# A change to a kernel

A Trainium2 kernel in raw Bass. Each change is traced through the code before it is run; then its result is given, and at the end why.

## The inputs

From the reference program:

~~~python
D_MODEL = 1024
BATCH = 1
SEQ = 256
DEPTH = 2
EPS = 1e-6
HG_HEADS = 4
HG_HEAD_DIM = 128
HG_DIM = HG_HEADS * HG_HEAD_DIM
GLA_HEADS = 4
GLA_DK = 64
GLA_DV = 128
GLA_KDIM = GLA_HEADS * GLA_DK
GLA_VDIM = GLA_HEADS * GLA_DV
GLA_RANK = 16
GLA_TAU = 16.0
LA_CHUNK = 64
NSA_HEADS = 8
NSA_KV_GROUPS = 2
NSA_REP = NSA_HEADS // NSA_KV_GROUPS
NSA_DH = 64
NSA_DIM = NSA_HEADS * NSA_DH
NSA_KV_DIM = NSA_KV_GROUPS * NSA_DH
CMP_STRIDE = 16
CMP_BLK = 2 * CMP_STRIDE
CMP_HID = 128
SLC_BLK = 64
N_SEL = 16
WIN = 512
Q_BLOCK = 128
ROPE_THETA = 500000.0
ROT_DIM = NSA_DH // 4
N_BRANCH = 3
FF_DIM = ((8 * D_MODEL // 3 + 255) // 256) * 256
IN_SPLITS = (HG_DIM, HG_DIM, HG_DIM, HG_DIM,
             GLA_KDIM, GLA_KDIM, GLA_VDIM, GLA_RANK, GLA_VDIM,
             NSA_DIM, NSA_KV_DIM, NSA_KV_DIM, NSA_KV_DIM, NSA_KV_DIM, NSA_KV_DIM, NSA_KV_DIM,
             3 * NSA_HEADS,
             N_BRANCH * D_MODEL)
IN_COLS = sum(IN_SPLITS)
CHUNK = 64
N_ODD = DEPTH // 2
def setup_inputs(seed=0):
    out = dict(first_inputs(seed))
    for name, value in second_inputs(seed + 1).items():
        if name != "x":
            out[name + "_2"] = value
    return out
def setup_inputs(seed=0):
    import zlib
    import numpy as np
    out = dict(_drawn_inputs(seed))
    spreads = {}
    factors = {'hg_lb': 2.908,
     'hg_norm_g': 4.204,
     'gla_norm_g': 3.474,
     'cmp_pos_k': 22.271,
     'pool_scale_2': 3.583,
     'rel_bias_2': 4.864,
     'ssm_conv_b_2': 5.849,
     'ssm_D_2': 3.702,
     'ssm_norm_w_2': 3.419,
     'moe_b_group_2': 17.644,
     'moe_b_expert_2': 22.626,
     'cmp_pos_v': 2.886,
     'norm2_g': 3.132}
    for name, (base, spread) in spreads.items():
        noise = np.random.default_rng([zlib.crc32(name.encode()), seed]).standard_normal(out[name].shape)
        drawn = base * np.exp(spread * noise) if base else spread * noise
        out[name] = __import__('jax').numpy.asarray(drawn.astype(out[name].dtype))
    for name, factor in factors.items():
        out[name] = (out[name] * factor).astype(out[name].dtype)
    return out
~~~

## The kernel

This version passes the check below. Parts that the changes do not touch are left out, as marked.

~~~python
from contextlib import ExitStack
import numpy as np
import concourse.bass as bass
from concourse import mybir
ALU = mybir.AluOpType
ACT = mybir.ActivationFunctionType
F32 = mybir.dt.float32
U32 = mybir.dt.uint32
AX_X = mybir.AxisListType.X
P = 128
T = 256
TT = T // P
D = 1024
KD = D // P
DEPTH = 2
# ... lines 16 to 18 left out
BLOCKS = 8
UNIT = BLOCKS * P
RING = 4
BANK = 512
HG_H, HG_D = 4, 128
GLA_H, GLA_DK, GLA_DV, GLA_RANK = 4, 64, 128, 16
GLA_TAU = 16.0
NSA_H, NSA_G, NSA_DH = 8, 2, 64
CMP_STRIDE, CMP_BLK, CMP_HID = 16, 32, 128
NCMP = T // CMP_STRIDE - 1
ROT = NSA_DH // 4
# ... lines 30 to 33 left out
LEVELS = 7
CHUNK = 64
POOL_WINDOWS = (2, 4, 8, 16)
ATT_H, ATT_DH = 8, 64
# ... lines 38 to 40 left out
SSM_H, SSM_P, SSM_G, SSM_N, SSM_CONV = 32, 64, 8, 128, 4
# ... lines 42 to 45 left out
def columns(spec):
    at, out = 0, {}
# ... lines 48 to 51 left out
CONST, N_CONST = columns([
    ("ident", P), ("ones", P), ("upper", P + P), ("chunk_neg", P), ("count", 4 * 16), ("iota4", 4), ("iota8", 8),
    ("rot", P), ("cos", T), ("sin", T), ("causal_neg", 3 * P), ("cmp_neg", TT * 32), ("cmp_keep", TT * 32),
# ... lines 55 to 61 stand in the diff
])
PAR2, N_PAR2 = columns([
    ("norm1_0", KD), ("norm1_1", KD), ("norm2_0", KD), ("norm2_1", KD), ("final", KD), ("final_1", KD),
# ... lines 65 to 68 left out
IN_AT = {}
# ... lines 70 to 95 left out
def rows(v):
    return np.broadcast_to(v.reshape(1, -1), (P, v.size))
def pack(spec, total, parts, dtype=np.float32):
    out = np.zeros((P, total), dtype)
    for name, a in parts.items():
        at, n = spec[name]
# ... lines 102 to 105 left out
def bias_of(rel):
    at = np.arange(P)[:, None] - np.concatenate([np.arange(P), np.arange(2 * P) - P])[None, :]
    return rel[:, np.clip(at, -REL, REL) + REL].transpose(1, 0, 2).reshape(P, -1)
def stream_hybrid(w_in, w1k, w1v, br_hg, br_gla, br_nsa, w_out, wg, wu, wd):
    def cols(name):
        at, n = IN_AT[name]
# ... lines 112 to 114 left out
        return np.concatenate([w, w], axis=2).reshape(D, 2 * P)
# ... lines 116 to 121 left out
    for b, w in enumerate((br_hg, br_gla, br_nsa)):
        branch = feature(w)
# ... lines 124 to 144 left out
def constants():
    i = np.arange(P)
    t = np.arange(T)
    s_, t_ = i[:, None], i[None, :]
    upper = (s_ <= t_).astype(np.float32)
    ones = np.ones((P, P), np.float32)
    zeros = np.zeros((P, P), np.float32)
    rot = np.zeros((P, P), np.float32)
    half = ROT // 2
    for base in (0, NSA_DH):
# ... lines 155 to 162 left out
    for base in (0, NSA_DH):
# ... lines 164 to 172 left out
    for lv in range(LEVELS - 1):
        m = 1 << lv
        level.append((sc // (2 * m) == tc // (2 * m)) & (sc // m % 2 == 0) & (tc // m % 2 == 1))
    return pack(CONST, N_CONST, {
        "ident": np.eye(P, dtype=np.float32), "ones": ones, "upper": np.concatenate([upper, ones], 1),
        "rot": rot, "cos": c, "sin": s,
        "causal_neg": np.concatenate([causal, zeros, causal], 1),
        "chunk_neg": np.where(t_ // CHUNK <= s_ // CHUNK, 0.0, NEG).astype(np.float32),
        "cmp_neg": np.where(keep, 0.0, NEG).astype(np.float32), "cmp_keep": keep.astype(np.float32),
# ... lines 182 to 195 stand in the diff
    def one(self):
        self.n += 1
        return 1
class InOrder:
    def __init__(self, eng, count):
        self.eng, self.count = eng, count
    def __call__(self, ins):
        ins.then_inc(self.count.sem, self.count.one())
        self.eng.wait_ge(self.count.sem, self.count.n)
class Ring:
    def __init__(self, dram, raw, high, low, raw_full, unit_done, high_done, split):
        self.dram, self.raw, self.high, self.low, self.raw_full = dram, raw, high, low, raw_full
        self.unit_done, self.high_done, self.split = unit_done, high_done, split
        self.place, self.loads, self.limit = 0, [0] * RING, N_UNITS
    def load(self, sp, index, slot):
        sp.dma_start(self.raw[:, slot, :], self.dram[index, :, :]).then_inc(self.raw_full[slot], 16)
# ... lines 212 to 218 left out
class Units:
    def __init__(self, ring, n):
        self.ring, self.first, self.n = ring, ring.place, n
# ... lines 222 to 233 left out
    def done(self, i):
        return self.ring.unit_done.sem, self.done0 + i + 1
# ... lines 236 to 238 left out
    def halves(self, i):
        s = (self.first + i) % RING
        return self.ring.high[:, s, :], self.ring.low[:, s, :]
    def scalar(self, act, i):
        if self.more[i]:
            s = (self.first + i) % RING
            act.wait_ge(*self.done(i))
            act.wait_ge(self.ring.raw_full[s], 16 * self.turn[i])
            self.ring.round_high(act, s).then_inc(self.ring.high_done.sem, 1)
    def vector(self, dve, i):
        if self.more[i]:
            dve.wait_ge(self.ring.high_done.sem, self.high0 + i + 1)
            self.ring.take_low(dve, (self.first + i) % RING).then_inc(self.ring.split.sem, 1)
    def sync(self, sp, which=None):
# ... lines 253 to 261 left out
class Product:
    def __init__(self, units, block0, tiles, kt, banks, token_major=False):
        self.units, self.block0, self.kt, self.banks, self.token_major = units, block0, kt, banks, token_major
        self.pairs = []
        for j in range((tiles + 1) // 2):
# ... lines 267 to 269 left out
            else:
                banks.done.n += 1
                done = (banks.done.sem, banks.done.n)
            b = banks.take()
            self.pairs.append((b, banks.reads[b] - 1, done, min(2, tiles - 2 * j)))
    def units_of(self, j):
        lo = self.block0 + 2 * j * self.kt
        hi = lo + self.pairs[j][3] * self.kt
# ... lines 278 to 280 left out
    def wait(self, eng, j):
        eng.wait_ge(*self.pairs[j][2])
# ... lines 283 to 285 left out
    def after_read(self, eng, j):
        eng.wait_ge(self.read(j), self.pairs[j][1] + 1)
    def tensor(self, pe, x, j, only=None):
        b, before, done, tiles = self.pairs[j]
        if before and not only:
            pe.wait_ge(self.banks.read[b], before)
        blk = self.block0 + 2 * j * self.kt
# ... lines 293 to 299 stand in the diff
                    i = blk // BLOCKS + k // 4
                    if m == 0 and k % 4 == 0:
                        self.units.arrived(pe, i)
                    at = k % 4 * 2 * P
                    ins = three_products(pe, self.banks.ps[:, self.banks.first + b, m * T:(m + 1) * T],
                                         (xh[:, k, m * P:(m + 1) * P], xl[:, k, m * P:(m + 1) * P]),
                                         [a[:, at:at + 2 * P] for a in self.units.halves(i)], k == 0, k == self.kt - 1)
                    if m == 1 and k % 4 == 3:
                        ins.then_inc(self.units.ring.unit_done.sem, 1)
                continue
            for k in range(self.kt):
                if blk % BLOCKS == 0 or (m == 0 and k == 0):
                    high, low = self.units.arrived(pe, blk // BLOCKS)
                at = blk % BLOCKS * P
                ins = three_products(pe, self.banks.ps[:, self.banks.first + b, m * T:(m + 1) * T], (high[:, at:at + P], low[:, at:at + P]),
                                     (xh[:, k, :], xl[:, k, :]), k == 0, k == self.kt - 1)
                if blk % BLOCKS == BLOCKS - 1:
                    ins.then_inc(self.units.ring.unit_done.sem, 1)
                elif m == tiles - 1 and k == self.kt - 1:
                    ins.then_inc(self.banks.done.sem, 1)
                blk += 1
class Banks:
    def __init__(self, ps, read, done, first, n):
        self.ps, self.read, self.done, self.first, self.n = ps, read, done, first, n
        self.reads, self.turn = [0] * n, 0
    def take(self):
        b = self.turn
# ... lines 327 to 333 stand in the diff
        counts = []
        def signal(name):
            counts.append(Count(sem(name)))
            return counts[-1]
        def sb(name, shape, scope=everywhere, dt=F32):
            return scope.enter_context(nc.sbuf_tensor(name, shape, dt))
        ps = everywhere.enter_context(nc.psum_tensor("ps", [P, 8, BANK], F32))
        raw = sb("raw", [P, RING, UNIT])
        high = sb("high", [P, RING, UNIT], dt=F32R)
# ... lines 343 to 350 left out
        sq = sb("sq", [P, KD, T])
        stat = sb("stat", [P, 4, T])
        small = sb("small", [P, 2, 8])
        lb = sb("lb", [P, DEPTH * HG_H])
# ... lines 355 to 361 stand in the diff
            return tile[:, at + lo:at + lo + (w - lo if n is None else n)]
        def P1(name):
            at, w = PAR1[name]
            return par1[:, at:at + w]
        def P2(name):
            at, w = PAR2[name]
            return par2[:, at:at + w]
        ident, ones = C("ident"), C("ones")
        ring = Ring(stream, raw, high, low, [sem(f"raw_full{i}") for i in range(RING)], signal("unit_done"),
# ... lines 371 to 377 stand in the diff
        squares, summed, variance, deviation = (signal(n) for n in ("squares", "summed", "variance", "deviation"))
        to_pe, to_pe2, to_act, to_act2, to_dve, to_dve2, c_ready = (
            signal(n) for n in ("for_tensor", "for_tensor2", "for_scalar", "for_scalar2", "for_vector",
# ... lines 381 to 388 stand in the diff
            return nc.Block()
        def tell(ins, count):
            return ins.then_inc(count.sem, count.one())
        with new_block() as block:
            @block.sync
            def _(sp):
                sp.dma_start(lb[:, :], lb_in).then_inc(loaded, 16)
# ... lines 396 to 400 left out
                sp.wait_ge(loaded, 16 * 5)
            @block.scalar
            def _(act):
                act.dma_start(xT[:, :, :], x_in).then_inc(loaded, 16)
# ... lines 405 to 416 stand in the diff
                    dve.wait_ge(ring.high_done.sem, s + 1)
                    ring.take_low(dve, s).then_inc(ring.split.sem, 1)
        ring.loads = [1] * RING
        ring.high_done.n = ring.split.n = RING
# ... lines 421 to 436 left out
        def rms_norm(gain, shift=None, out=None, width=D):
            out, halves = (sq if out is None else out), out is not xT
            with new_block() as block:
                @block.scalar
                def _(act):
# ... lines 442 to 444 left out
                    for k in range(0, KD if halves else 0, 2):
                        act.wait_ge(to_act.sem, to_act.base + k // 2 + 1)
# ... lines 447 to 466 left out
        def low_half(dve, c, x):
            dve.wait_ge(to_dve.sem, to_dve.base + c + 1)
            dve.tensor_tensor(hl[:, 2 * c:2 * c + 2, :], x[:, 2 * c:2 * c + 2, :], hh[:, 2 * c:2 * c + 2, :].bitcast(F32),
                              ALU.subtract)
        def residual_product(n_units, kt, x, gate=None, mods=None):
# ... lines 472 to 521 left out
        with new_block() as block:
            @block.vector
            def _(dve):
# ... lines 525 to 529 left out
                dve.wait_ge(to_dve.sem, to_dve.base + 1)
# ... lines 531 to 533 left out
                dve.wait_ge(to_dve.sem, to_dve.base + 2)
# ... lines 535 to 541 left out
            def _(act):
                for c in range(KD // 2):
                    square_tiles(act, c)
                act.wait_ge(to_act.sem, to_act.base + 1)
                act.activation(lbw[:, 3, :], lbw[:, 1, :], ACT.Exp)
                tell(act.activation(lbw[:, 4, :], lbw[:, 2, :], ACT.Exp), to_dve)
                act.wait_ge(to_act.sem, to_act.base + 2)
                tell(act.activation(lbw[:, 0, :], lbw[:, 5, :], ACT.Ln), to_dve)
        class Projections:
            def __init__(self):
# ... lines 552 to 559 stand in the diff
            def take(self, n):
                self.mine = range(self.mine.stop, self.mine.stop + n)
                return self.mine
            def units(self, p):
                return list(self.pairs[p][1].units_of(self.pairs[p][2]))
# ... lines 565 to 573 stand in the diff
                for i in units[:-1]:
                    self.w.scalar(act, i)
                if name in ("hq", "hog", "gog"):
                    dst = {"hq": hq, "hog": hog, "gog": gog}[name]
                    acc = prod.wait(act, j)
                    act.activation(dst[:, 2 * j:2 * j + 2, :], acc.rearrange("p (m t) -> p m t", m=2), ACT.Silu) \
                        .then_inc(prod.read(j), 1)
                self.w.scalar(act, units[-1])
# ... lines 582 to 621 left out
        def log_sigmoid_tail(act, buf, wait_for, tell_to):
            done = InOrder(act, act_step)
            if wait_for is not None:
                act.wait_ge(*wait_for)
# ... lines 626 to 631 stand in the diff
            mine = proj.take(n)
            with new_block() as block:
# ... lines 634 to 641 left out
                def _(dve):
# ... lines 643 to 646 left out
                    dve.wait_ge(to_dve.sem, to_dve.base + 1)
# ... lines 648 to 656 left out
                    dve.wait_ge(to_dve.sem, to_dve.base + 2)
# ... lines 658 to 663 left out
                def _(act):
                    log_sigmoid_tail(act, dist, (to_act.sem, to_act.base + 1), to_dve)
                    proj.scalar(act, mine[0])
                    act.wait_ge(to_act.sem, to_act.base + 2)
                    act.activation(flat(hk[:, :, :]), flat(hk[:, :, :]), ACT.Exp)
                    log_sigmoid_tail(act, dist, (to_act.sem, to_act.base + 3), to_dve)
                    for p in mine[1:]:
                        proj.scalar(act, p)
        def prepare_gla(proj, n):
            mine = proj.take(n)
            with new_block() as block:
# ... lines 675 to 690 left out
                def _(dve):
                    done = InOrder(dve, dve_step)
                    dve.wait_ge(to_dve.sem, to_dve.base + 1)
# ... lines 694 to 696 left out
                    dve.wait_ge(to_dve.sem, to_dve.base + 2)
# ... lines 698 to 702 left out
                    dve.wait_ge(to_dve2.sem, to_dve2.base + 1)
                    done(dve.scalar_tensor_tensor(flat(gg[:, :, :]), flat(gg[:, :, :]), 0.0, W[:, 2, 0:2 * T],
                                                  ALU.min, ALU.subtract))
                    dve.tensor_scalar(gg[:, :, :], gg[:, :, :], 1.0 / GLA_TAU, None, ALU.mult)
                @block.scalar
                def _(act):
# ... lines 709 to 732 stand in the diff
            def place(h, t):
# ... lines 734 to 745 stand in the diff
                    proj.sync(sp)
# ... lines 747 to 767 stand in the diff
                    def pick(step):
                        dve.wait_ge(score_done.sem, score_done.base + step + 1)
                        if step:
                            dve.wait_ge(prob_ready.sem, prob_ready.base + step)
                        for i in range(per_head):
                            to = scores[:, i * group:(i + 1) * group, :]
                            seen = ps[:, bank_of(step) + i, 0:group * CHUNK].rearrange("p (h t) -> p h t", h=group)
                            if step == 0:
                                ins = dve.tensor_tensor(to, seen, C("eye_chunk").unsqueeze(1)
                                                        .broadcast_to([P, group, CHUNK]), ALU.mult)
                            else:
                                mask = C("level", (step - 1) * CHUNK, CHUNK).bitcast(U32).unsqueeze(1) \
# ... lines 780 to 795 stand in the diff
                    for h in range(4):
                        cols = slice(h % 2 * T, (h % 2 + 1) * T)
# ... lines 798 to 804 left out
                    for p in tail[:1]:
                        proj.vector(dve, p)
# ... lines 807 to 815 stand in the diff
                    for p in tail[1:]:
# ... lines 817 to 854 stand in the diff
                        ins = act.activation(flat(sq[:, 2 * i:2 * i + 2, :]), ps[:, 4 + i, :], ACT.Square)
                    tell(ins, squares)
                    act.wait_ge(variance.sem, variance.base + 1)
                    tell(act.activation(cstat[:, 0, 0:8], cstat[:, 0, 0:8], ACT.Sqrt), deviation)
# ... lines 859 to 886 stand in the diff
                        if step >= 2:
                            pe.wait_ge(prob_ready.sem, prob_ready.base + step - 1)
                        f3 = fold[(step - 1) % 2].rearrange("p (f t) -> p f t", f=tiles)
                        for h in range(4):
                            if step == LAST:
                                i, c0 = cross_place(h)
# ... lines 893 to 895 left out
                            for t in range(TT):
                                i, c0 = place(h, t)
# ... lines 898 to 903 left out
                                for j in range(P // CHUNK):
                                    lo = j * CHUNK
# ... lines 906 to 933 stand in the diff
                        for t in range(TT):
                            ins = pe.matmul(ps[:, 6, 2 * h + t:2 * h + t + 1], sq[:, h, t * P:(t + 1) * P], ones[:, 0:1],
# ... lines 936 to 939 left out
                    pe.wait_ge(rstd_ready.sem, rstd_ready.base + 1)
# ... lines 941 to 948 left out
        def attention(block, items, q_of, k_of, add_of, weight_of, small, prob, turned, values, act_after,
# ... lines 950 to 952 left out
            def _(pe):
                def score(i):
                    if i >= 2:
                        pe.wait_ge(to_pe.sem, to_pe.base + i - 1)
# ... lines 957 to 959 left out
                def turn(i):
                    pe.wait_ge(prob_ready.sem, prob_ready.base + i + 1)
# ... lines 962 to 976 left out
            def _(dve):
                done = InOrder(dve, dve_step)
                def rows_max(i):
                    s = small[:, i % 2, :]
                    dve.wait_ge(score_done.sem, score_done.base + i + 1)
# ... lines 982 to 985 left out
                    dve.wait_ge(to_pe.sem, to_pe.n)
# ... lines 987 to 990 left out
                def normalise(i):
                    s = small[:, i % 2, :]
                    dve.wait_ge(to_dve.sem, to_dve.base + i + 1)
# ... lines 994 to 1010 left out
                def exponentials(i):
                    s = small[:, i % 2, :]
                    act.wait_ge(to_act.sem, to_act.base + i + 1)
                    for t, (lo, hi) in enumerate(parts):
                        ins = act.activation(prob[i % 2][:, lo:hi], prob[i % 2][:, lo:hi], ACT.Exp,
                                             bias=s[:, 2 + t:3 + t], accum_out=s[:, 4 + t:5 + t])
                    tell(ins, to_dve)
# ... lines 1018 to 1047 left out
            def tensor(self, pe, p):
                n, c = divmod(p, 3)
                if c < 2:
                    self.gate[n].tensor(pe, h, 0, only=c)
                else:
                    b = n // (KD // 2)
                    self.branch[n].tensor(pe, (yh[:, b, :, :], yl[:, b, :, :]), 0)
            def scalar(self, act, p):
                n, c = divmod(p, 3)
                w, i = self.units[p]
                if c == 1:
                    acc = self.gate[n].wait(act, 0)
                    if n >= 2:
                        self.branch[n - 2].after_read(act, 0)
                    act.activation(self.sig(n), acc, ACT.Tanh, scale=0.5).then_inc(self.gate[n].read(0), 1)
                w.scalar(act, i)
# ... lines 1064 to 1348 left out
        ADA = 6 * KD
# ... lines 1350 to 1365 left out
            def scalar(self, act):
                act.wait_ge(c_loaded, 16 * (self.layer + 1))
                tell(act.activation(self.c[:, :], self.c[:, :], ACT.Silu), c_ready)
# ... lines 1369 to 1383 left out
        def swiglu_hidden(fh, fl, mods):
# ... lines 1385 to 1388 left out
            with new_block() as block:
# ... lines 1390 to 1399 left out
                def _(act):
                    mods.scalar(act)
                    for i in range(KF // 2):
                        w.scalar(act, 4 * i)
                        acc = prod.wait(act, 2 * i)
                        if i >= 4:
                            act.wait_ge(to_act.sem, to_act.base + i - 3)
# ... lines 1407 to 1412 left out
                def _(dve):
                    for i in range(KF // 2):
# ... lines 1415 to 1421 left out
                        dve.wait_ge(to_dve.sem, to_dve.base + i + 1)
# ... lines 1423 to 1425 left out
        for layer in range(DEPTH):
            branches = ExitStack()
            hf = sb(f"hf_{layer}", [P, HG_H, T], branches)
            hq = sb(f"hq_{layer}", [P, HG_H, T], branches)
            hk = sb(f"hk_{layer}", [P, HG_H, T], branches)
            hv = sb(f"hv_{layer}", [P, TT, 512], branches)
            hog = sb(f"hog_{layer}", [P, 4, T], branches)
            gq = sb(f"gq_{layer}", [P, 2, T], branches)
            gk = sb(f"gk_{layer}", [P, 2, T], branches)
            gg = sb(f"gg_{layer}", [P, 2, T], branches)
            gv = sb(f"gv_{layer}", [P, TT, 512], branches)
            glr = sb(f"glr_{layer}", [P, T], branches)
            gates = sb(f"gates_{layer}", [P, TT, 24], branches)
            gog = sb(f"gog_{layer}", [P, 4, T], branches)
            qk = sb(f"qk_{layer}", [P, 10, T], branches)
            vc = sb(f"vc_{layer}", [P, 2, T], branches)
            vsw = sb(f"vsw_{layer}", [P, TT, 2 * P], branches)
            yh = sb(f"yh_{layer}", [P, 3, 4, T], branches, F32R)
# ... lines 1444 to 1455 stand in the diff
                @block.scalar
                def _(act):
                    act.dma_start(par1[:, :], par1_in[layer, :, :]).then_inc(par_loaded, 16)
                    act.wait_ge(par_loaded, 16 * (layer + 1))
            rms_norm(P1("norm1"))
# ... lines 1461 to 1473 stand in the diff
            windows = ring.claim(4)
            mix.claim(mix.turns - 3)
# ... lines 1476 to 1508 left out
        def gate(l, i):
# ... lines 1510 to 1573 left out
            bias = sb("bias", [P, ATT_H, 3 * P], pa)
# ... lines 1575 to 2187 left out
                    def exponentials(hd):
                        act.wait_ge(bc_done.sem, bc_done.base + hd + 1)
                        if hd >= 4:
                            act.wait_ge(y_done.sem, y_done.base + hd - 3)
                        o = ps[:, 6 + hd % 2, :]
                        act.activation(seg[:, hd % 4, 0:T], o[:, 0:T], ACT.Exp, bias=nacs[:, 0, hd:hd + 1])
                        tell(act.activation(seg[:, hd % 4, T:T + P], o[:, T:T + P], ACT.Exp,
                                            bias=nacs[:, 1, hd:hd + 1]), exp_done)
# ... lines 2196 to 2253 left out
def kernel(x, norm1_g, w_in, hg_lb, hg_norm_g, gla_w2, gla_b, gla_norm_g, cmp_pos_k, cmp_pos_v,
# ... lines 2255 to 2261 left out
    A = np.asarray
    fc = lambda v: feature_columns(A(v))
# ... lines 2264 to 2273 left out
    stream = np.concatenate(units)
# ... lines 2275 to 2286 left out
    par2 = pack(PAR2, N_PAR2, {
# ... lines 2288 to 2290 left out
        "pool_scale": fc(pool_scale_2[0]), "conv_w": np.stack([fc(ssm_conv_w_2[0][i]) for i in range(SSM_CONV)], 1),
        "conv_b": fc(ssm_conv_b_2[0]), "dt_b": rows(A(ssm_dt_bias_2[0])), "a_log": rows(A(ssm_A_log_2[0])),
        "d_skip": fc(np.repeat(A(ssm_D_2[0]), SSM_P)), "ssm_norm": fc(ssm_norm_w_2[0]),
# ... lines 2294 to 2300 stand in the diff
    arrays = {f"in_{n}": np.ascontiguousarray(a) for n, a in arrays.items()}
    aps = {n: nc.dram_tensor(n, a.shape, mybir.dt.from_np(a.dtype), kind="ExternalInput").ap()
# ... lines 2303 to 2308 stand in the diff
~~~

## The check

Each version is built for the chip and then run in the instruction-level simulator with its race detector on. The run must end, and the outputs must be finite and agree with the reference within bounds. A version can fail by a data race, a semaphore race, a deadlock, NaN or inf, wrong values, a read of memory that it has not written, or a refusal by the build. The simulator fills memory that was never written with NaN and refuses most reads of bytes that still belong to an earlier tile.

## Change 1, to the kernel above

~~~diff
--- before.py
+++ after.py
@@ -55,7 +55,6 @@
     ("level", (LEVELS - 1) * CHUNK), ("eye_chunk", CHUNK),
 ])
 N_KEPT = CONST["rot"][0]
-N_TABLES = (LEVELS + 3) * P
 PAR1, N_PAR1 = columns([
     ("norm1", KD), ("norm2", KD), ("hg_norm", HG_H), ("gla_norm", GLA_H), ("gla_b", 2), ("gla_w2", 2 * P),
     ("pos_k", 16), ("pos_v", 16), ("w2_k", P), ("w2_v", NSA_DH),
@@ -182,14 +181,6 @@
         "count": rows(count), "iota4": rows(np.arange(4.0)), "iota8": rows(np.arange(8.0)), "level": np.concatenate(level, 1).astype(np.float32),
         "eye_chunk": (sc == tc).astype(np.float32),
     })
-def sum_tables():
-    s_, t_ = np.arange(P)[:, None], np.arange(P)[None, :]
-    out = []
-    for lv in range(LEVELS):
-        mid = t_ // (2 << lv) * (2 << lv) + (1 << lv)
-        out.append(np.where(t_ < mid, (s_ > t_) & (s_ < mid), (s_ >= mid) & (s_ <= t_)))
-    out += [s_ > t_, out[-1], s_ <= t_]
-    return np.concatenate(out, 1).astype(np.float32)
 class Count:
     def __init__(self, sem):
         self.sem, self.n, self.base = sem, 0, 0
@@ -293,7 +284,7 @@
         xh, xl = x
         for m in range(tiles):
             if only is not None and m != only:
-                blk += self.kt
+                blk += 0 if self.token_major else self.kt
                 continue
             if self.token_major:
                 for k in range(self.kt):
@@ -327,7 +318,7 @@
         self.turn = (b + 1) % self.n
         self.reads[b] += 1
         return b
-def hybrid_and_moe(nc, stream, const_in, par1_in, lb_in, par2_in, ada_in, c_in, bias_in, tables_in, x_in, out):
+def hybrid_and_moe(nc, stream, const_in, par1_in, lb_in, par2_in, ada_in, c_in, bias_in, x_in, out):
     with ExitStack() as everywhere:
         def sem(name):
             return everywhere.enter_context(nc.semaphore(name))
@@ -355,7 +346,6 @@
         hybrid = ExitStack()
         const1 = sb("hybrid_const", [P, N_CONST - N_KEPT], hybrid)
         par1 = sb("par1", [P, N_PAR1], hybrid)
-        tables = sb("sum_tables", [P, N_TABLES], hybrid, F32R)
         def C(name, lo=0, n=None):
             at, w = CONST[name]
             tile, at = (const, at) if at < N_KEPT else (const1, at - N_KEPT)
@@ -371,7 +361,7 @@
                     signal("high_done"), signal("unit_split"))
         banks = Banks(ps, [sem(f"bank_read{i}") for i in range(4)], signal("bank_done"), 0, 4)
         mix_banks = Banks(ps, [sem(f"mix_bank_read{i}") for i in range(2)], banks.done, 2, 2)
-        loaded, tables_loaded = sem("inputs_loaded"), sem("tables_loaded")
+        loaded = sem("inputs_loaded")
         par_loaded = sem("layer_parameters_loaded")
         stored = sem("output_stored")
         dve_step, act_step, pool_step = signal("dve_step"), signal("act_step"), signal("pool_step")
@@ -381,8 +371,6 @@
                                 "for_vector2", "silu_of_c_ready"))
         pv_done, pt_ready, pt_done, score_done, prob_ready = (
             signal(n) for n in ("values_weighted", "transposed_ready", "transposed", "scores_done", "probs_ready"))
-        def flat(a):
-            return a.rearrange("p a b -> p (a b)")
         def new_block():
             for c in counts:
                 c.base = c.n
@@ -405,12 +393,9 @@
                 act.dma_start(const[:, :], const_in[:, 0:N_KEPT]).then_inc(loaded, 16)
                 act.dma_start(const1[:, :], const_in[:, N_KEPT:N_CONST]).then_inc(loaded, 16)
                 act.dma_start(par2[:, :], par2_in).then_inc(loaded, 16)
-                act.dma_start(flat(sq[:, :, :])[:, 0:N_TABLES], tables_in).then_inc(tables_loaded, 16)
                 for s in range(RING):
                     act.wait_ge(ring.raw_full[s], 16)
                     ring.round_high(act, s).then_inc(ring.high_done.sem, 1)
-                act.wait_ge(tables_loaded, 16)
-                act.copy(tables[:, :], flat(sq[:, :, :])[:, 0:N_TABLES])
             @block.vector
             def _(dve):
                 for s in range(RING):
@@ -552,8 +537,7 @@
                 self.w = ring.claim(sum(n for _, n in UNITS1[:15]))
                 self.pairs, at = [], 0
                 for name, n in UNITS1[:15]:
-                    prod = Product(self.w, at * BLOCKS, n, KD, banks if len(self.pairs) < 6 else mix_banks,
-                                   name in ("hi", "gv", "nvsw"))
+                    prod = Product(self.w, at * BLOCKS, n, KD, banks, name in ("hi", "gv", "nvsw"))
                     self.pairs += [(name, prod, j) for j in range((n + 1) // 2)]
                     at += n
                 self.mine = range(0)
@@ -565,9 +549,9 @@
             def sync(self, sp):
                 for p in self.mine:
                     self.w.sync(sp, self.units(p))
-            def tensor(self, pe, p):
+            def tensor(self, pe, p, only=None):
                 _, prod, j = self.pairs[p]
-                prod.tensor(pe, h, j)
+                prod.tensor(pe, h, j, only=only)
             def scalar(self, act, p):
                 name, prod, j = self.pairs[p]
                 units = self.units(p)
@@ -626,6 +610,8 @@
             done(act.activation(buf, buf, ACT.Abs))
             done(act.activation(buf, buf, ACT.Exp, scale=-1.0))
             tell(act.activation(buf, buf, ACT.Ln, bias=1.0), tell_to)
+        def flat(a):
+            return a.rearrange("p a b -> p (a b)")
         def prepare_hgrn(layer, proj, n):
             c, dist = W[:, 1, :], W[:, 2, :]
             c3, dist3 = (a.rearrange("p (h t) -> p h t", h=HG_H) for a in (c, dist))
@@ -709,24 +695,21 @@
                     for p in mine:
                         proj.scalar(act, p)
                     log_sigmoid_tail(act, W[:, 2, 0:2 * T], (to_act.sem, to_act.base + 1), to_dve2)
-        g_turned, g_high, g_low, sums_ready, sums_taken, decays_taken, late_scores = (
-            signal(n) for n in ("gates_turned", "gates_rounded", "gates_split", "gate_sums_ready", "gate_sums_taken",
-                                "decays_taken", "late_scores_copied"))
-        rstd_ready, rstd_spread = signal("head_rstd_ready"), signal("head_rstd_spread")
-        def linear_attention(q, k, v, g, tiles, dk, gate, gain, branch, decays, proj, n_steps, n_tail):
+        rstd_ready, rstd_spread, blocks_laid = signal("head_rstd_ready"), signal("head_rstd_spread"), signal("blocks_laid")
+        def linear_attention(q, k, v, g, tiles, dk, gate, gain, branch, proj, plan, n_tail):
+            n_steps = sum(only != 0 for step in plan for _, only in step)
             taken = list(proj.take(n_steps + n_tail))
             mine, tail = taken[:n_steps], taken[n_steps:]
             n = tiles * T
+            b = W[:, 0, 0:n]
+            b4 = b.rearrange("p (f t s) -> p f t s", f=tiles, t=TT)
             fold = [W[:, 1, 0:n], W[:, 2, 0:n]]
-            gh, gl = (rounded[:, i * 2 * BANK:(i + 1) * 2 * BANK].rearrange("p (t n) -> p t n", t=TT) for i in range(2))
+            decay = [flat(sq[:, 4 * i:4 * i + tiles, :]) for i in range(2)]
             qf, kf = flat(q[:, :, :]), flat(k[:, :, :])
-            per_head, wide = P // dk, tiles * P
-            fills = tiles
+            per_head = P // dk
             LAST = LEVELS + 1
-            first = W[:, 0, 0:BANK].rearrange("p (i t) -> p i t", i=8)
-            cross = W[:, 0, BANK:2 * BANK].rearrange("p (h t) -> p h t", h=4)
-            def decay(lv):
-                return decays[lv // 2 % 2][:, lv % 2, :]
+            group = 8 // per_head
+            laid = W[:, 0, :].rearrange("p (i t) -> p i t", i=8)
             def head(buf3, h, t, lo=0, m=P):
                 at = h % per_head * dk
                 return buf3[at:at + dk, h // per_head, t * P + lo:t * P + lo + m]
@@ -734,12 +717,13 @@
                 return (0, 4 * t + h) if per_head == 1 else (h % 2, 2 * t + h // 2)
             def cross_place(h):
                 return (0, h) if per_head == 1 else (h % 2, h // 2)
-            group = 8 // per_head
             def slot(h, t):
                 i, c = place(h, t)
                 return i * group + c
             def bank_of(step):
                 return 4 + step % 2 * 2
+            def finished(step):
+                return [mine[p] for p, only in plan[step] if only != 0]
             with new_block() as block:
                 @block.sync
                 def _(sp):
@@ -747,21 +731,32 @@
                 @block.vector
                 def _(dve):
                     done = InOrder(dve, dve_step)
-                    def split_gates():
-                        dve.wait_ge(g_high.sem, g_high.base + 1)
+                    for f in range(tiles):
                         for t in range(TT):
-                            ins = dve.tensor_tensor(gl[:, t, 0:wide], ps[:, t, 0:wide], gh[:, t, 0:wide].bitcast(F32),
-                                                    ALU.subtract)
-                        tell(ins, g_low)
+                            ins = dve.tensor_tensor_scan(b4[:, f, t, :], ones, g[:, f, t * P:(t + 1) * P], 0.0,
+                                                         ALU.mult, ALU.add)
+                    done(ins)
                     def halves(a, lv):
                         m = 1 << lv
                         v4 = a.rearrange("p (n two m) -> p n two m", two=2, m=m)
                         return v4[:, :, 0, :], v4[:, :, 1, :]
+                    def exponents(lv):
+                        if lv >= 2:
+                            dve.wait_ge(to_pe.sem, to_pe.base + lv - 1)
+                        first, second = halves(b, lv)
+                        e1, e2 = halves(decay[lv % 2], lv)
+                        ref = first[:, :, (1 << lv) - 1:1 << lv].broadcast_to(list(first.shape))
+                        dve.tensor_tensor(e1, ref, first, ALU.subtract)
+                        if lv < LEVELS:
+                            ins = dve.tensor_tensor(e2, second, ref, ALU.subtract)
+                        else:
+                            ins = dve.tensor_copy(e2, second)
+                        tell(ins, to_act)
                     def weigh(lv):
-                        dve.wait_ge(decays_taken.sem, decays_taken.base + fills * (lv // 2 + 1))
+                        dve.wait_ge(to_dve.sem, to_dve.base + lv + 1)
                         if lv >= 2:
                             dve.wait_ge(score_done.sem, score_done.base + lv)
-                        e1, e2 = halves(decay(lv), lv)
+                        e1, e2 = halves(decay[lv % 2], lv)
                         f1, f2 = halves(fold[lv % 2], lv)
                         dve.tensor_tensor(f1, halves(kf, lv)[0], e1, ALU.mult)
                         tell(dve.tensor_tensor(f2, halves(qf, lv)[1], e2, ALU.mult), to_pe)
@@ -780,16 +775,27 @@
                                     .broadcast_to([P, group, CHUNK])
                                 ins = dve.copy_predicated(to, mask, seen)
                         tell(ins, prob_ready)
-                    split_gates()
+                    exponents(0)
                     for step in range(LAST + 1):
                         if step < LAST:
+                            if step + 1 < LAST:
+                                exponents(step + 1)
                             weigh(step)
+                        if step == LEVELS:
+                            dve.wait_ge(to_act.sem, to_act.base + LAST)
+                            done(dve.memset(laid[CHUNK:P, :, 0:CHUNK], 0.0))
                         if step < LEVELS:
                             pick(step)
                         if step:
-                            for p in mine[step - 1:step]:
+                            for p in finished(step - 1):
                                 proj.vector(dve, p)
-                    for p in mine[LAST:]:
+                    dve.wait_ge(score_done.sem, score_done.base + LAST + 1)
+                    for i in range(per_head):
+                        w = 4 // per_head
+                        ins = dve.tensor_copy(cross[:, i * w:(i + 1) * w, :],
+                                              ps[:, bank_of(LAST) + i, 0:w * P].rearrange("p (h t) -> p h t", h=w))
+                    tell(ins, prob_ready)
+                    for p in finished(LAST):
                         proj.vector(dve, p)
                     dve.wait_ge(pv_done.sem, pv_done.base + 1)
                     dve.wait_ge(squares.sem, squares.base + 1)
@@ -807,9 +813,9 @@
                     dve.wait_ge(rstd_spread.sem, rstd_spread.base + 1)
                     for i in range(2):
                         half = W[:, 1, i * BANK:(i + 1) * BANK]
-                        tell(dve.tensor_tensor(half, half, ps[:, 6 + i, :], ALU.mult), to_act)
+                        tell(dve.tensor_tensor(half, half, ps[:, 6 + i, :], ALU.mult), to_act2)
                     for i in range(2):
-                        dve.wait_ge(to_dve.sem, to_dve.base + i + 1)
+                        dve.wait_ge(to_dve2.sem, to_dve2.base + i + 1)
                         c = slice(2 * i, 2 * i + 2)
                         dve.tensor_tensor(flat(yl[:, branch, c, :]), W[:, 1, i * BANK:(i + 1) * BANK],
                                           flat(yh[:, branch, c, :]).bitcast(F32), ALU.subtract)
@@ -817,38 +823,23 @@
                         proj.vector(dve, p)
                 @block.scalar
                 def _(act):
-                    act.wait_ge(g_turned.sem, g_turned.base + 1)
-                    for t in range(TT):
-                        ins = act.copy(gh[:, t, 0:wide], ps[:, t, 0:wide])
-                    tell(ins, g_high)
-                    def exponentials(pair):
-                        for f in range(fills):
-                            i = pair * fills + f
-                            act.wait_ge(sums_ready.sem, sums_ready.base + i + 1)
-                            if pair >= 2:
-                                act.wait_ge(to_pe.sem, to_pe.base + 2 * (pair - 1))
-                            to = decays[pair % 2].rearrange("p l (f t s) -> p f t l s", f=fills, t=TT)
-                            seen = ps[:, i % 2, :].rearrange("p (t l s) -> p t l s", t=TT, l=2)
-                            tell(act.activation(to[:, f, :, :, :], seen, ACT.Exp), decays_taken)
-                    exponentials(0)
-                    for step in range(LAST + 1):
-                        if step in (1, 3, 5):
-                            exponentials((step + 1) // 2)
-                        for p in mine[step:step + 1]:
-                            proj.scalar(act, p)
-                    done = InOrder(act, act_step)
+                    for lv in range(LEVELS + 1):
+                        act.wait_ge(to_act.sem, to_act.base + lv + 1)
+                        tell(act.activation(decay[lv % 2], decay[lv % 2], ACT.Exp), to_dve)
+                        if lv:
+                            for p in finished(lv - 1):
+                                proj.scalar(act, p)
                     act.wait_ge(prob_ready.sem, prob_ready.base + LEVELS)
-                    done(act.copy(first[0:CHUNK, :, :], scores[0:CHUNK, :, :]))
+                    act.copy(laid[0:CHUNK, :, 0:CHUNK], scores[0:CHUNK, :, :])
+                    act.copy(laid[CHUNK:P, :, CHUNK:P], scores[CHUNK:P, :, :])
                     act.wait_ge(score_done.sem, score_done.base + LEVELS + 1)
                     for i in range(per_head):
-                        act.copy(scores[0:CHUNK, i * group:(i + 1) * group, :],
-                                 ps[0:CHUNK, bank_of(LEVELS) + i, 0:group * CHUNK].rearrange("p (h t) -> p h t", h=group))
-                    act.wait_ge(score_done.sem, score_done.base + LAST + 1)
-                    for i in range(per_head):
-                        w = 4 // per_head
-                        ins = act.copy(cross[:, i * w:(i + 1) * w, :],
-                                       ps[:, bank_of(LAST) + i, 0:w * P].rearrange("p (h t) -> p h t", h=w))
-                    tell(ins, late_scores)
+                        ins = act.copy(laid[0:CHUNK, i * group:(i + 1) * group, CHUNK:P],
+                                       ps[0:CHUNK, bank_of(LEVELS) + i, 0:group * CHUNK].rearrange("p (h t) -> p h t", h=group))
+                    tell(ins, blocks_laid)
+                    for step in (LEVELS, LAST):
+                        for p in finished(step):
+                            proj.scalar(act, p)
                     act.wait_ge(pv_done.sem, pv_done.base + 1)
                     act.wait_ge(to_pe.sem, to_pe.base + LAST)
                     for i in range(2):
@@ -859,28 +850,12 @@
                     for p in tail[:1]:
                         proj.scalar(act, p)
                     for i in range(2):
-                        act.wait_ge(to_act.sem, to_act.base + i + 1)
-                        tell(act.copy(flat(yh[:, branch, 2 * i:2 * i + 2, :]), W[:, 1, i * BANK:(i + 1) * BANK]), to_dve)
+                        act.wait_ge(to_act2.sem, to_act2.base + i + 1)
+                        tell(act.copy(flat(yh[:, branch, 2 * i:2 * i + 2, :]), W[:, 1, i * BANK:(i + 1) * BANK]), to_dve2)
                     for p in tail[1:]:
                         proj.scalar(act, p)
                 @block.tensor
                 def _(pe):
-                    for t in range(TT):
-                        for f in range(tiles):
-                            ins = pe.transpose(ps[:, t, f * P:(f + 1) * P], g[:, f, t * P:(t + 1) * P], ident)
-                    tell(ins, g_turned)
-                    def gate_sums(pair):
-                        for f in range(fills):
-                            i = pair * fills + f
-                            if i >= 2:
-                                pe.wait_ge(decays_taken.sem, decays_taken.base + i - 1)
-                            for t in range(TT):
-                                o = ps[:, i % 2, t * T:(t + 1) * T]
-                                at = pair * T + (t * T if pair == 3 else 0)
-                                m = tables[:, at:at + T]
-                                pe.matmul(o, gh[:, t, f * P:(f + 1) * P], m, start=True, stop=False)
-                                ins = pe.matmul(o, gl[:, t, f * P:(f + 1) * P], m, start=False, stop=True)
-                            tell(ins, sums_ready)
                     for step in range(LAST + 1):
                         if step:
                             pe.wait_ge(to_pe.sem, to_pe.base + step)
@@ -906,28 +881,17 @@
                                     ins = pe.matmul(out_[lo:lo + CHUNK, :], head(a, h, t, lo, CHUNK),
                                                     head(c, h, t, lo, CHUNK), start=True, stop=True)
                         tell(ins, score_done)
-                        if step == 0:
-                            pe.wait_ge(g_low.sem, g_low.base + 1)
-                            gate_sums(0)
-                        if step in (1, 3, 5):
-                            gate_sums((step + 1) // 2)
-                        for p in mine[step:step + 1]:
-                            proj.tensor(pe, p)
-                    pe.wait_ge(prob_ready.sem, prob_ready.base + LEVELS)
-                    pe.wait_ge(late_scores.sem, late_scores.base + 1)
+                        for p, only in plan[step]:
+                            proj.tensor(pe, mine[p], only)
+                    pe.wait_ge(prob_ready.sem, prob_ready.base + LEVELS + 1)
+                    pe.wait_ge(blocks_laid.sem, blocks_laid.base + 1)
                     for h in range(4):
-                        cols = slice(h * P, (h + 1) * P)
-                        for t in range(TT):
-                            o = ps[:, 4 + h // 2, h % 2 * T + t * P:h % 2 * T + (t + 1) * P]
-                            i = slot(h, t)
-                            if t:
-                                c, c0 = cross_place(h)
-                                pe.matmul(o, v[:, 0, cols], cross[:, c * (4 // per_head) + c0, :], start=True,
-                                          stop=False, skip_group_check=True)
-                            pe.matmul(o[:, 0:CHUNK], v[0:CHUNK, t, cols], first[0:CHUNK, i, :], start=(t == 0),
-                                      stop=True, skip_group_check=True)
-                            ins = pe.matmul(o[:, CHUNK:P], v[:, t, cols], scores[:, i, :], start=(t == 0), stop=True,
-                                            skip_group_check=True)
+                        o = ps[:, 4 + h // 2, h % 2 * T:(h % 2 + 1) * T]
+                        vh = [v[:, t, h * P:(h + 1) * P] for t in range(TT)]
+                        i, c0 = cross_place(h)
+                        pe.matmul(o[:, 0:P], vh[0], laid[:, slot(h, 0), :], start=True, stop=True)
+                        pe.matmul(o[:, P:T], vh[1], laid[:, slot(h, 1), :], start=True, stop=False)
+                        ins = pe.matmul(o[:, P:T], vh[0], cross[:, i * (4 // per_head) + c0, :], start=False, stop=True)
                     tell(ins, pv_done)
                     pe.wait_ge(squares.sem, squares.base + 1)
                     for h in range(4):
@@ -1444,12 +1408,12 @@
             yl = sb(f"yl_{layer}", [P, 3, 4, T], branches, F32R)
             W = sb(f"W_{layer}", [P, 3, 4 * T], branches)
             scores = sb(f"scores_{layer}", [P, 8, CHUNK], branches)
-            rounded = sb(f"rounded_{layer}", [P, 4 * BANK], branches, F32R)
+            cross = sb(f"cross_{layer}", [P, 4, P], branches)
             cstat = sb(f"cstat_{layer}", [P, 4, 16], branches)
             kcd = sb(f"kcd_{layer}", [P, 2 * NCMP], branches)
             vcm = sb(f"vcm_{layer}", [P, NSA_G * NSA_DH], branches)
             hid = sb(f"hid_{layer}", [P, 2, 2 * NCMP], branches)
-            both = rounded[:, :].rearrange("p (i j c) -> p i j c", i=2, j=16)
+            both = sb(f"window_halves_{layer}", [P, 2, 16, 2 * (2 * NCMP + 2)], branches, F32R)
             pc = W[:, 1, 0:BANK].rearrange("p (t h n) -> p t h n", t=TT, h=NSA_H)
             ptc = W[:, 2, 0:BANK].rearrange("p (i t) -> p i t", i=4)
             with new_block() as block:
@@ -1461,13 +1425,11 @@
             proj = Projections()
             project(proj, 4)
             prepare_hgrn(layer, proj, 3)
-            linear_attention(hq, hk, hv, hf, HG_H, HG_D, hog, P1("hg_norm"), 0,
-                             [sq[:, :, :].rearrange("p (l f) t -> p l (f t)", l=2),
-                              qk[:, 0:8, :].rearrange("p (l f) t -> p l (f t)", l=2)], proj, 6, 2)
+            linear_attention(hq, hk, hv, hf, HG_H, HG_D, hog, P1("hg_norm"), 0, proj,
+                             [[(0, None)], [(1, None)], [(2, 0)], [(2, 1)], [(3, 0)], [(3, 1)], [(4, 0)], [(4, 1)], [(5, None)]], 2)
             prepare_gla(proj, 1)
-            linear_attention(gq, gk, gv, gg, GLA_H * GLA_DK // P, GLA_DK, gog, P1("gla_norm"), 1,
-                             [sq[:, 4 * i:4 * i + 4, :].rearrange("p (l f) t -> p l (f t)", l=2) for i in range(2)],
-                             proj, 4, 2)
+            linear_attention(gq, gk, gv, gg, GLA_H * GLA_DK // P, GLA_DK, gog, P1("gla_norm"), 1, proj,
+                             [[(0, None)], [(1, 0)], [(1, 1)], [(2, 0)], [(2, 1)], [(3, 0)], [(3, 1)], [], [(4, None)]], 1)
             assert proj.mine.stop == len(proj.pairs)
             mix = Mix()
             mix.claim(3)
@@ -2294,7 +2256,7 @@
         "w_dt": k_major(ssm[:, SSM_IN + KX * P:]), "router_0": router(0), "router_1": router(1),
         "router_b0": router_bias(0), "router_b1": router_bias(1)})
     arrays = {"stream": stream, "const": constants(), "par1": par1, "par2": par2,
-              "lb": np.concatenate([fc(hg_lb[l]) for l in range(DEPTH)], 1), "bias": bias_of(A(rel_bias_2[0])), "tables": sum_tables(), "c": rows(A(c_2)),
+              "lb": np.concatenate([fc(hg_lb[l]) for l in range(DEPTH)], 1), "bias": bias_of(A(rel_bias_2[0])), "c": rows(A(c_2)),
               "ada": np.concatenate([A(ada_w_2[l]).T.reshape(-1, P, D) for l in range(2)]),
               "xT": A(x)[0].T.reshape(KD, P, T).transpose(1, 0, 2)}
     nc = bacc.Bacc("TRN2", target_bir_lowering=False, num_devices=1)
@@ -2303,6 +2265,6 @@
            for n, a in arrays.items()}
     out = nc.dram_tensor("out", (P, KD, T), F32, kind="ExternalOutput").ap()
     hybrid_and_moe(nc, aps["in_stream"], aps["in_const"], aps["in_par1"], aps["in_lb"], aps["in_par2"], aps["in_ada"], aps["in_c"], aps["in_bias"],
-                   aps["in_tables"], aps["in_xT"], out)
+                   aps["in_xT"], out)
     r = run_bass_kernel_spmd(nc, [arrays], core_ids=[0])
     return np.ascontiguousarray(r.results[0]["out"].transpose(2, 1, 0).reshape(1, T, D))
~~~

### Trace

1. The diff, hunk by hunk.
- `N_TABLES`, `sum_tables()`, `tables`, `tables_loaded` and the staging DMA through `sq` go.
- `Product.tensor`: a skipped tile advances `blk` by 0 when token-major.
- `flat` moves below `log_sigmoid_tail`.
- `Projections` uses `banks` (PSUM 0-3) throughout; `tensor` takes `only`.
- `linear_attention`: DVE scans give `b` in `W[:,0]`; decays use `sq`; `laid` is in `W[:,0]`; `cross` is a new tensor; `plan` sets projection timing; `blocks_laid` is a new semaphore; the late handshakes use `to_act2`/`to_dve2`.
- The PV matmuls are reshaped.
- `rounded` goes; `cross` and a separate `both` are allocated. Calls and arguments follow.

2. Removed inputs. The sync queue still waits `16 * 5` on `loaded`, and the tables DMA counted on its own semaphore, so that count stays whole. `tables_in` leaves the signature and the call together. Space: minus 5120 and 8192 bytes, plus 2048 (`cross`) and 2*16*64*4 = 8192 (`both`), so it shrinks by 3072 bytes per partition.

3. Are `flat` and `rounded` used where they no longer exist? The printed uses of `flat` are in functions defined after it; no printed line of the lower-bound block calls it. `rounded` has no remaining printed use. The unprinted lines cannot settle more.

4. Does `both` rely on bytes that `gh`/`gl` once filled? Its last axis is 2*(2*15+2) = 64, which is two halves of 32 columns. Its writer is in omitted lines, so this stays a small residue.

5. Token-major with `only`. With kt = 8 a pair holds two units, `i = blk // BLOCKS + k // 4`. Both tiles must read the same two units, so adding 0 is right; adding 8 would have shifted by one unit. For `only=0`, `arrived` runs at k = 0 and 4; `only=1` follows on the same PE queue and increments `unit_done` at k = 3 and 7. The bank wait is `if before and not only`: taken for None and 0, skipped for 1, where tile 0 already waited. For feature tiles, blk at m = 1 is a multiple of 8, so `high, low` are fetched.

6. Plan counts. HG: entries with `only != 0` are p0, p1, p2, p3, p4, p5, so n_steps = 6, tail 2. GLA: p0 to p4 give 5, tail 1. The total 4+3+8+1+6 = 22 matches the old consumption, so the assert holds. No p in `mine` lacks its finishing entry.

7. Scan and exponents. Each scan computes 1*state + g over 128 columns, restarting per (f, t). For lv = 0, m = 1: `e1` = 0, `e2` = g at t. For lv = 3: `ref` is b at mid-1, so `e1` sums t+1..mid-1 and `e2` sums mid..t, as the old tables did. For lv = 7, m = 128: first is tile 0, second tile 1; `e1` sums s > t and `e2` copies the inclusive sum. The tables held the same three cases. Exponents are non-positive up to rounding, so Exp does not overflow. `done(ins)` makes the DVE wait for the last scan before `b` is read.

8. Decay buffers. `exponents(2)` overwrites `decay[0]` after `to_pe >= base+1`, the completion of `weigh(0)`, its last reader; `exponents(7)` waits base+6, completion of `weigh(5)`. ACT exponentiates after `to_act >= base+lv+1`; `weigh(lv)` waits `to_dve >= base+lv+1`. `fold` reuse waits `score_done >= base+lv`, the PE step that read `weigh(lv-2)`. ACT's Square into `sq` waits `to_pe >= base+8`, after the final `weigh`.

9. Could `laid` overwrite a live `b`? Both occupy `W[:,0]`. The last reader is `exponents(7)`, issued at step 6, whose tell is the eighth `to_act`. The memset waits `to_act >= base+LAST` = 8, and ACT has passed its lv = 7 wait for the same value before its copies. The four quadrants written are disjoint: memset at rows 64-127, columns 0-63; ACT on the other three. That closes it on values, not on queue order.

10. PV inputs. `prob_ready` receives picks 0..6, seven, then the cross copy, eight; PE waits `base+LEVELS+1` = 8, which covers the memset too since it was waited out before. `blocks_laid` covers ACT's copies. Bank 4/5 from step 8 was read by the cross copy; bank 6/7 from step 7 by ACT before `blocks_laid`. PE step 8 writes bank 4 after `prob_ready >= base+7`, pick(6) finished. All PSUM readers precede their overwrite.

11. PV arithmetic. `laid[0:64, :, 64:128]` takes step 7, the diagonal blocks take scores rows 0-63 and 64-127, the lower left is 0. The group on `o[:, P:T]` opens and accumulates `cross` immediately, with no start=True between. By the Trainium skill's PSUM page, a start clears bits of the bank and not data, so finished columns survive. The operands are fp32 in SBUF.

12. Deadlock, HG. p2 at PE step 2 needs slots refreshed from p0: ACT does it after Exp 1, DVE after pick(1), and neither needs PE step 2. p3 at step 4 needs p1: after Exp 2 and pick(2). p4 at step 6 needs bank reuse from p0 and units from p2, finished at step 3 and served at DVE step 4. DVE step 8 waits for ACT's `finished(7)`, behind `score_done >= 8`; PE step 7 needs `to_pe` 7 and `prob_ready` 6, already issued. PE step 8's scores precede its projection and need `to_pe` 8 from DVE step 7. No cycle. GLA's empty step 7 gives empty lists on both engines.

13. Banks 0-3. The old gate work in banks 0 and 1 is gone, and linear attention's own scores use 4-7, so the wider rotation meets nothing printed. The matmuls of `prepare_gla` are left out, as is the use of `mix_banks` in `Mix`. `mix_banks.read` now starts without projection reads, but counts and increments both come from the same `take` calls.

14. Late handshakes. `to_act2` gets two tells and two waits, `to_dve2` likewise; `to_act` is now wholly the exponents' semaphore. The printed code balances.

15. Weighing. The riskiest new access is the overlay of `laid` on `b`, closed by `dve.wait_ge(to_act.sem, to_act.base + LAST)` and by ACT's lv = 7 wait. Residues are cancellation in the fp32 prefix sums, the unseen `prepare_gla` bank, and the fill of `both`; none shows a fault. The forecast is a pass.

Verdict before the run: it passes the check (chance of passing: 82 in 100).

### Result

The version passed the check. It also gave the right result on a Trainium2 chip.

## Why change 1 passed

A near version failed with a data race:

~~~text
RaceCondition: Single-core race (core 0)
READ(high) without proper synchronization with prior op WRITE(high) which is Activation instruction #56, but this READ is only synchronized with Activation instructions through #55.
Prior Instruction I-979 : ACT TensorCopy wait:S[raw_full2]>=96 out=[dt.float32r@high_set+2048:[[4096, 128], [1, 1024]]] in=[dt.float32@raw_set+2048:[[4096, 128], [1, 1024]]]  update:S[high_done]++1
[cut]
~~~

From that version to this one:

~~~diff
--- before.py
+++ after.py
@@ -285,5 +285,5 @@
         for m in range(tiles):
             if only is not None and m != only:
-                blk += self.kt
+                blk += 0 if self.token_major else self.kt
                 continue
             if self.token_major:
~~~

The easiest place to break is the split projection. The plans now issue a pair in two parts, such as `(2, 0)` and `(2, 1)`, and some pairs are token-major. There kt = 8, a pair owns two units, and both tiles read both units: `i = blk // BLOCKS + k // 4`. The skip `blk += 0 if self.token_major else self.kt` keeps i at the pair's first and second unit for `only=1`.

With `blk += self.kt` (8 blocks, one unit), tile 1 would read the second unit and the next pair's first. The wait is issued only under `if m == 0 and k % 4 == 0`, so an `only=1` call waits for no unit. That matches the message: a READ of `high` ordered with Activation only through #55, while #56 (I-979) rounds slot 2 after `S[raw_full2]>=96`, its sixth load. The message does not name the reader, but the one differing line changes only the block index after a skipped token-major tile, so the reader is tile 1 of a split token-major pair.

The earlier kernel had the same skip line, but `proj.tensor` passed no `only`, so no projection reached it. The printed `only=c` calls are on `self.gate[n]`, whose construction is left out.

The deciding rule comes from the code: in the token-major layout, tile 1 may read only units whose arrival the same pair's tile 0 awaited. The pass in the simulator and the separate chip result agree.

The trace in hindsight. The forecast was right. Step 5 decided it: adding 0 keeps both tiles on the same two units, and adding 8 shifts by one unit. It noted that `arrived` runs for `only=0` alone, but did not say that a shifted read would therefore be unwaited, which is what the near run reports. Recounted: 3072 bytes saved, 22 pairs, `prob_ready` reaching 8, `to_act` reaching 8 before the memset. The fill of `both` in step 4 and the `prepare_gla` banks in step 13 rested on left-out lines; the result settles that neither fails this check. The fp32 prefix-sum cancellation named in step 15 stayed within the bounds on these inputs.

To carry over. When a multi-tile product is split into separate calls, recompute the index a skipped tile leaves behind for each layout, and check that each unit the later call reads was awaited by the earlier one or is awaited by the later call itself.
